# A change to a kernel

A Trainium2 kernel in raw Bass. Each change is traced through the code before it is run; then its result is given, and at the end why.

## The inputs

From the reference program:

~~~python
D_MODEL = 1024
BATCH = 1
SEQ = 512
DEPTH = 1
D_MIX = D_MODEL
N_HEADS_A = 8
HEAD_DIM_A = 64
D_A = N_HEADS_A * HEAD_DIM_A
N_IDX_HEADS = 8
IDX_DIM = 32
TOPK_MAX = 256
Q_BLOCK = 128
N_HEADS_M = 4
HEAD_DIM_M = 128
D_M = N_HEADS_M * HEAD_DIM_M
CONV_K = 4
CHUNK = 64
N_GROUPS = 4
EXPERTS_PER_GROUP = 8
N_EXPERTS = N_GROUPS * EXPERTS_PER_GROUP
TOP_K_EXPERTS = 2
D_EXPERT = 256
D_PLE = 256
LN_EPS = 1e-5
NEG_BIG = -1e30
DEEPNORM_ALPHA = (2.0 * DEPTH) ** 0.25
DEEPNORM_BETA = (8.0 * DEPTH) ** -0.25
IN_SPLITS = (D_A, D_A, D_A, N_IDX_HEADS * IDX_DIM, IDX_DIM, N_IDX_HEADS, D_M, D_M, D_M, D_M, N_HEADS_M, N_HEADS_M)
D_IN_PROJ = 3 * D_A + N_IDX_HEADS * IDX_DIM + IDX_DIM + N_IDX_HEADS + 4 * D_M + 2 * N_HEADS_M
kernel_name = 'hymba_dsa_mlstm_hiermoe_deepnorm'
~~~

The reference program's inputs, by name, type and shape:

~~~text
x: float32 [1, 512, 1024]
p: float32 [1, 1, 512, 256]
w_in: float32 [1, 1024, 3888]
b_igate: float32 [1, 4]
b_fgate: float32 [1, 4]
conv_w: float32 [1, 4, 1024]
conv_b: float32 [1, 1024]
gn_w: float32 [1, 512]
w_out: float32 [1, 1024, 1024]
ln1_g: float32 [1, 1024]
ln1_b: float32 [1, 1024]
router_group_w: float32 [1, 1024, 4]
router_group_b: float32 [1, 4]
router_expert_w: float32 [1, 1024, 32]
router_expert_b: float32 [1, 32]
expert_w_gate: float32 [1, 32, 1024, 256]
expert_w_up: float32 [1, 32, 1024, 256]
expert_w_down: float32 [1, 32, 256, 1024]
ln2_g: float32 [1, 1024]
ln2_b: float32 [1, 1024]
ple_gate_w: float32 [1, 1024, 1024]
ple_proj_w: float32 [1, 256, 1024]
~~~

## The kernel

This version passes the check below. Parts that the changes do not touch are left out, as marked.

~~~python
import concourse.bass as bass
from concourse import mybir
from contextlib import ExitStack
F32 = mybir.dt.float32
F32R = mybir.dt.float32r
BF16 = mybir.dt.bfloat16
I32 = mybir.dt.int32
ALU = mybir.AluOpType
ACT = mybir.ActivationFunctionType
AXX = mybir.AxisListType.X
P = 128
SEQ, DM = 512, 1024
NT, NK = SEQ // P, DM // P
# ... lines 14 to 26 left out
PW = NK * P
WIDE = 3 * P
NE, EG, GROUPS = 32, 8, 4
DE = 256
BLOCKS = SEQ // P
GW = 2048
EW = 3 * GW
SLOTS = 4
SEATS = 64
WIDES = 8
ORDER = [0, 1, 2, 3, 4, 8, 9, 5, 10, 11, 6, 12, 13, 7] + list(range(14, NE))
ITEM = [(n, 2 * r + q if r < WIDES else r + WIDES) for n, r in enumerate(ORDER) for q in range(2 if r < WIDES else 1)]
ITEMS = len(ITEM)
# ... lines 40 to 45 stand in the diff
TAKEN = -3.0e38
def hybrid_layer(nc, d, out, x1_dram, pair_dram):
    ctx = ExitStack()
    with ctx:
        def sb(name, shape, dt=F32):
            return ctx.enter_context(nc.sbuf_tensor(name, shape, dt))
        def sem(name):
            return ctx.enter_context(nc.semaphore(name))
        raw = sb("raw", [P, 12 * PW])
        res = sb("res", [P, NT * DM])
        y = sb("y", [P, NT, DM])
        pa = sb("pa", [P, 9536])
# ... lines 58 to 71 left out
        row_got, row_put = sb("row_got", [P, ITEMS], I32), sb("row_put", [P, ITEMS], I32)
        order = sb("order", [P, NE], I32)
        most = sb("most", [P, 1], I32)
        with ExitStack() as shared:
            w_hi = shared.enter_context(nc.sbuf_tensor("w_hi", [P, 6 * PW], F32R))
            w_lo = shared.enter_context(nc.sbuf_tensor("w_lo", [P, 6 * PW], F32R))
            a_hi = shared.enter_context(nc.sbuf_tensor("a_hi", [P, NK, SEQ], F32R))
            a_lo = shared.enter_context(nc.sbuf_tensor("a_lo", [P, NK, SEQ], F32R))
        slots = sb("slots", [P, 12 * PW])
        rows_x = sb("rows_x", [P, 2 * NK * SEQ])
        bank = [ctx.enter_context(nc.psum_tensor(f"bank{i}", [P, 512], F32)) for i in range(8)]
        proj_bank = bank[0:2]
        score_bank = bank[2:4]
        turn_bank, attn_bank = bank[4], bank[5]
        lstm_bank = bank[6:8]
        turned_1 = [bank[4], bank[0], bank[5], bank[1], bank[6], bank[2], bank[7], bank[3]]
        turned_2 = bank[0:4]
        gu_bank = [bank[0], bank[6]]
        index_bank = [bank[2], bank[3], bank[5], bank[7]]
        x_raw = res[:, :].rearrange("p (k t) -> p k t", k=NK)
        RAWS = 2
        wide_raw = raw[:, RAWS * PW:RAWS * PW + NK * WIDE]
        scratch = raw[:, RAWS * PW + NK * WIDE:12 * PW]
        index_hi, index_lo = (m[:, 3 * PW:3 * PW + SMALL * SEQ].rearrange("p (a t) -> p a t", a=SMALL)
                              for m in (w_hi, w_lo))
        at16 = 3 * PW + SMALL * SEQ
        w16_hi, w16_lo = (m[:, at16:at16 + PW].rearrange("p (k c) -> p k c", k=NK) for m in (w_hi, w_lo))
# ... lines 99 to 101 left out
        SO = [None, 0, 256, 640]
# ... lines 103 to 118 left out
        def take(n):
            at[0] += n
            return pa[:, at[0] - n:at[0]]
# ... lines 122 to 136 left out
        row_inv = small[:, 16:24].rearrange("p (t h) -> p t h", h=2)
        best = small[:, 24:48].rearrange("p (b n) -> p b n", b=3)
        den = small[:, 48:52]
        den_inv = small[:, 52:56]
        stats = small[:, 56:80].rearrange("p (s c) -> p s c", s=NT)
# ... lines 142 to 148 stand in the diff
        r_bias = take(36)
        one_g, eq_g, dif_g = [take(NT * GROUPS).rearrange("p (t g) -> p t g", t=NT) for _ in range(3)]
        one_e = [take(NT * EG).rearrange("p (t e) -> p t e", t=NT) for _ in range(2)]
        e_log, eq_e = [take(NT * EG).rearrange("p (t e) -> p t e", t=NT) for _ in range(2)]
        picked = take(NT * NE).rearrange("p (t e g) -> p t e g", t=NT, e=EG)
# ... lines 154 to 163 left out
        token, tile_256, col_key, sort_base, half_row = take(1), take(2 * NT), take(ITEMS), take(NE), take(1)
# ... lines 165 to 173 left out
        y_flat = y[:, :, :].rearrange("p t c -> p (t c)")
        HD = DM // 2
        x_got = [y_flat[:, i * HD:(i + 1) * HD] for i in range(4)]
        xt = [rows_x[:, i * HD:(i + 1) * HD] for i in range(2)]
        y_out = [rows_x[:, (2 + i) * HD:(3 + i) * HD] for i in range(4)]
        ht = rows_x[:, 6 * HD:6 * HD + P]
        spare = 6 * HD + P
# ... lines 181 to 186 stand in the diff
            return raw[:, 2 * GW + t * 2 * DM:2 * GW + (t + 1) * 2 * DM].rearrange("p (k c) -> p k c", k=2)
        wr_raw = y_flat[:, GW + 1024:GW + 1024 + NK * 36].rearrange("p (k c) -> p k c", k=NK)
        stat8 = small[:, 0:48].rearrange("p (t c) -> p t c", t=NT)
        mv8 = small[:, 48:56].rearrange("p (t c) -> p t c", t=NT)
# ... lines 191 to 196 stand in the diff
        s_x = [sem(f"s_x{c}") for c in range(4)]
        s_const = sem("s_const")
        s_w16 = sem("s_w16")
        s_raw = [sem(f"s_raw{i}") for i in range(RAWS)]
        s_xhi, s_xlo = sem("s_xhi"), sem("s_xlo")
# ... lines 202 to 222 left out
        s_quarter = [sem(f"s_quarter{q}") for q in range(4)]
# ... lines 224 to 230 left out
        s_x1t, s_x1hi, s_x1lo = sem("s_x1t"), sem("s_x1hi"), sem("s_x1lo")
        s_rc = sem("s_rc")
        s_wr, s_wrs, s_rp, s_rt, s_ra = sem("s_wr"), sem("s_wrs"), sem("s_rp"), sem("s_rt"), sem("s_ra")
        s_rb = sem("s_rb")
# ... lines 235 to 241 stand in the diff
        s_put = [sem(f"s_put{a}") for a in range(4)]
        s_block = sem("s_block")
        s_xt, s_xv = sem("s_xt"), sem("s_xv")
        s_silu, s_h, s_th, s_ht = sem("s_silu"), sem("s_h"), sem("s_th"), sem("s_ht")
# ... lines 246 to 252 stand in the diff
        UNIT = [(3 - i % 3, i % 4 + 4 * (i // 12)) for i in range(3 * HI_)]
        def kind(n):
            return (None, n) if n < SMALL else ((n - SMALL) // STEPS, (n - SMALL) % STEPS)
        def step_no(g, j):
            return SMALL + g * STEPS + j
# ... lines 258 to 269 left out
        def group(m, q):
            return m[:, q * GW:(q + 1) * GW].rearrange("p (u c) -> p u c", u=4)
        OSLOT = [1, 2, 0, 1]
        ORAW = [0, GW, 8192, 8192 + GW]
# ... lines 274 to 276 left out
        def expert_blocks(eng, run):
            run(0, 0, 0)
            fullest = eng.value_load(most[0:1, 0:1], min_val=0, max_val=SEQ)
            with eng.If(fullest > P):
                with eng.Fori(1, SEQ // SEATS) as b:
                    run(b, b * NE + ITEMS - NE, b * NE - NE)
        def wait_count(eng, sem_, value):
            if isinstance(value, int) and value <= 0:
                return
            eng.wait_ge(sem_, value)
            if not isinstance(value, int) and eng in (nc.sync, nc.gpsimd):
                eng.sem_inc(s_idle, 1)
# ... lines 289 to 295 stand in the diff
            for e in range(SLOTS):
                step(e, e, e)
            with eng.Fori(1, NE // SLOTS - 1) as i:
                for s in range(SLOTS):
                    step(SLOTS * i + s, s, None)
            for e in range(NE - SLOTS, NE):
                step(e, e % SLOTS, e)
        block = ctx.enter_context(nc.Block())
        @block.sync
        def _(sp):
            for c in range(4):
                sp.dma_start(x_raw[:, 2 * c:2 * c + 2, :], d["xT"][:, 2 * c:2 * c + 2, :]).then_inc(s_x[c], 16)
                if c == 0:
                    sp.dma_start(raw[:, 0:PW], d["w_in"][0, :, :]).then_inc(s_raw[0], 16)
# ... lines 310 to 313 left out
            for i in range(1, NPIECE):
# ... lines 315 to 317 left out
                sp.dma_start(raw[:, r * PW:(r + 1) * PW], d["w_in"][i, :, :]).then_inc(s_raw[r], 16)
# ... lines 319 to 327 left out
            for q in range(4):
                sp.dma_start(raw[:, ORAW[q]:ORAW[q] + GW], d["w_out"][OUT_Q[q], :, :]).then_inc(s_quarter[q], 16)
# ... lines 330 to 338 left out
            def load(e, s, q):
                src = d["w_exp"][bass.ds(e, 1), :, q * GW:(q + 1) * GW].rearrange("a p c -> p (a c)")
                sp.dma_start(pieces[s][q], src).then_inc(s_ew[s][q], 16)
            def first_items():
                sp.wait_ge(s_olo, 2)
                for q in range(3):
                    load(0, 0, q)
                for q in range(3):
                    if q:
                        sp.wait_ge(s_olo, 2 + q)
                    load(1, 1, q)
# ... lines 350 to 353 left out
                for s in (2, 3):
                    for q in range(2):
                        load(s, s, q)
                sp.wait_ge(s_rp, 2)
                for s in (2, 3):
                    load(s, s, 2)
                sp.dma_start(ln_g, d["ln2_g"].partition_broadcast(P)).then_inc(s_lnw2, 16)
                sp.dma_start(ln_b, d["ln2_b"].partition_broadcast(P)).then_inc(s_lnw2, 16)
                sp.dma_start(p_raw, d["pT"]).then_inc(s_pr, 16)
                sp.dma_start(proj_raw, d["ple_proj"]).then_inc(s_pw, 16)
                sp.wait_ge(s_rows, 3)
                before = None
                for n in range(SLOTS, NE):
                    e = sp.value_load(order[0:1, ORDER[n]:ORDER[n] + 1], min_val=0, max_val=NE - 1)
                    for q in range(2):
                        if n >= RINGS:
                            sp.wait_ge(s_gu, 2 * LAST[n - RINGS] + q + 1)
                        load(e, n % RINGS, q)
                    if n > RINGS:
                        sp.wait_ge(s_dn, LAST[n - RINGS - 1] + 1)
                    if n > SLOTS:
                        load(before, (n - 1) % RINGS, 2)
# ... lines 376 to 420 stand in the diff
            g = nc.gpsimd
            g.memset(w_hi[:, at16:at16 + PW].bitcast(F32), 0.0).then_inc(s_pad, 1)
            g.memset(w_lo[:, at16:at16 + PW].bitcast(F32), 0.0).then_inc(s_pad, 1)
            g.memset(ident[:, :], 0.0).then_inc(s_setup, 1)
# ... lines 425 to 443 left out
            def split(i):
                pool.wait_ge(s_whi, i + 1)
                r = i % RAWS
                g.tensor_tensor(ring(w_lo, i), raw[:, r * PW:(r + 1) * PW], ring(w_hi, i).bitcast(F32),
                                ALU.subtract).then_inc(s_wlo, 1)
            def split_wide(grp):
                pool.wait_ge(s_widehi, grp + 1)
                g.tensor_tensor(wide(w_lo), wide_raw, wide(w_hi).bitcast(F32), ALU.subtract).then_inc(s_widelo, 1)
# ... lines 452 to 481 left out
            def split_out(q):
                pool.wait_ge(s_ohi, q + 1)
                g.tensor_tensor(group(w_lo, OSLOT[q]), raw[:, ORAW[q]:ORAW[q] + GW].rearrange("p (u c) -> p u c", u=4),
                                group(w_hi, OSLOT[q]).bitcast(F32), ALU.subtract).then_inc(s_olo, 1)
# ... lines 486 to 497 left out
            g.iota(col_key[:, 0:FIXED].rearrange("p (e q) -> p e q", q=2), pattern=[[EG, SLOTS], [1, 2]], base=0,
                   channel_multiplier=0, **flags).then_inc(s_rc, 1)
            for e in range(SLOTS):
                g.memset(sort_base[:, e:e + 1], float(NE - 1 - e + (SLOTS - e) * 2 ** 15)).then_inc(s_rc, 1)
            g.iota(sort_base[:, SLOTS:NE], pattern=[[-1, NE - SLOTS]], base=NE - 1 - SLOTS, channel_multiplier=0,
# ... lines 503 to 521 left out
            def scatter(T, s, c):
                wait_count(pool, s_outa, T + 1)
                g.indirect_dma_start(out=pair_halves,
                                     out_offset=bass.IndirectOffsetOnAxis(ap=row_put[:, c:c + 1], axis=0),
                                     in_=y_out[s], in_offset=None,
                                     bounds_check=4 * SEQ - 1, oob_is_err=False).then_inc(s_put[s], 16)
            def run(b, base, first):
# ... lines 529 to 544 left out
                        scatter(base + i - 1, (i - 1) % 4, column[i - 1])
                scatter(base + items - 1, (items - 1) % 4, column[items - 1])
                for s in range(4):
                    wait_count(pool, s_got[s], 4 * (base + items))
                for s in range(4):
# ... lines 550 to 566 stand in the diff
            def round_piece(i):
                if i >= RING:
                    act.wait_ge(s_proj, step_of(i - RING) + 1)
                r = i % RAWS
                act.wait_ge(s_raw[r], 16 * (i // RAWS + 1))
                a.activation(ring(w_hi, i), raw[:, r * PW:(r + 1) * PW], ACT.Copy).then_inc(s_whi, 1)
            def round_wide(grp):
# ... lines 574 to 576 left out
                a.activation(wide(w_hi), wide_raw, ACT.Copy).then_inc(s_widehi, 1)
            def evacuate(n):
                act.wait_ge(s_proj, n + 1)
                grp, j = kind(n)
                src = proj_bank[n % 2]
                if grp is None:
                    a.activation(index_hi[:, j, :], src[:, :], ACT.Copy).then_inc(s_evac, 1)
                    return
                par = grp % 2
                if j == 0:
# ... lines 587 to 590 left out
                    a.activation(q_t[:, par, :], src[:, :], ACT.Identity, scale=q_scale[:, grp:grp + 1])\
                        .then_inc(s_evac, 1)
                elif j == 1:
                    a.activation(k_t[:, par, :], src[:, :], ACT.Copy).then_inc(s_evac, 1)
                elif j < TALL:
                    if grp >= 1:
                        act.wait_ge(s_cacc, 8 * grp)
                    a.activation(pre[:, j - 2, 3:515], src[:, :], ACT.Copy).then_inc(s_evac, 1)
                else:
# ... lines 600 to 604 left out
                    a.activation(v_a[:, par, t, :], src[:, 0:P], ACT.Copy)
                    a.activation(v_m[:, par, t, 0:P], src[:, P:2 * P], ACT.Copy)
                    a.activation(o_m[:, par, t, :], src[:, 2 * P:WIDE], ACT.Tanh, scale=0.5).then_inc(s_evac, 1)
# ... lines 608 to 635 left out
            def lstm_hidden(h):
# ... lines 637 to 639 left out
                for half in range(2):
                    a.activation(hidden[:, 2 * half:2 * half + 2, :],
                                 lstm_bank[half][:, 0:258].rearrange("p (s c) -> p s c", s=2), ACT.Copy)\
# ... lines 643 to 664 left out
            def round_x(c):
                act.wait_ge(s_x[c], 16)
                a.activation(a_hi[:, 2 * c:2 * c + 2, :], x_raw[:, 2 * c:2 * c + 2, :], ACT.Copy).then_inc(s_xhi, 1)
# ... lines 668 to 674 left out
            a.activation(w16_hi.rearrange("p k (g c) -> p k g c", g=4)[:, :, :, 0:4],
                         w16.rearrange("p k (g c) -> p k g c", g=4), ACT.Copy).then_inc(s_w16s, 1)
# ... lines 677 to 693 left out
            def round_out(q):
                act.wait_ge(s_quarter[q], 16)
# ... lines 696 to 699 left out
                a.activation(group(w_hi, OSLOT[q]), raw[:, ORAW[q]:ORAW[q] + GW].rearrange("p (u c) -> p u c", u=4),
                             ACT.Copy).then_inc(s_ohi, 1)
            for j in range(NG):
                work(NG, j)
                for i in (2 * j, 2 * j + 1):
# ... lines 705 to 707 left out
                    a.activation(a_hi[:, TURNS[i], :], proj_bank[i % 2][:, :], ACT.Copy).then_inc(s_yhi, 1)
# ... lines 709 to 712 left out
            a.activation(w_hi[:, WR_AT:3 * GW], wr_raw.rearrange("p k c -> p (k c)"), ACT.Copy).then_inc(s_wrs, 1)
            def copy_logits(half):
                act.wait_ge(s_rp, half + 1)
                c = slice(half * 2 * P, (half + 1) * 2 * P)
                a.activation(logit_rows[:, c], bank[4][0:36, c], ACT.Copy).then_inc(s_ra, 1)
            for u in range(2 * NT):
                t, half = u // 2, u % 2
                act.wait_ge(s_x1t, u + 1)
                a.activation(a_hi[:, 4 * half:4 * half + 4, t * P:(t + 1) * P],
                             turned_1[u][:, :].rearrange("p (k c) -> p k c", k=4), ACT.Copy).then_inc(s_x1hi, 1)
                if u == 5:
                    copy_logits(0)
            copy_logits(1)
            act.wait_ge(s_rt, RT_GROUP)
            a.activation(dif_g, dif_g, ACT.Exp).then_inc(s_ra, 1)
            act.wait_ge(s_rt, RT_SECOND)
# ... lines 729 to 735 stand in the diff
                wait_count(act, s_h, T)
                a.activation(silu_g, gu_bank[par][:, 0:P], ACT.Silu).then_inc(s_silu, 1)
            def put_out(T, s):
# ... lines 739 to 744 stand in the diff
                        silu(T, T % 2)
# ... lines 746 to 751 stand in the diff
                    if known != 0:
                        put_out(base + e - 1, (s - 1) % 4)
# ... lines 754 to 776 stand in the diff
                    round_gate(2)
                act.wait_ge(s_x2t, u + 1)
                a.activation(a_hi[:, 4 * half:4 * half + 4, t * P:(t + 1) * P],
                             turned_2[u % 4][:, :].rearrange("p (k c) -> p k c", k=4), ACT.Copy).then_inc(s_x2hi, 1)
            round_gate(3)
# ... lines 782 to 789 stand in the diff
            for c in range(4):
                dve.wait_ge(s_xhi, c + 1)
                v.tensor_tensor(a_lo[:, 2 * c:2 * c + 2, :], x_raw[:, 2 * c:2 * c + 2, :],
                                a_hi[:, 2 * c:2 * c + 2, :].bitcast(F32), ALU.subtract).then_inc(s_xlo, 1)
            dve.wait_ge(s_w16s, 1)
            w16_parts = [m.rearrange("p k (g c) -> p k g c", g=4)[:, :, :, 0:4] for m in (w16_lo, w16_hi)]
            v.tensor_tensor(w16_parts[0], w16.rearrange("p k (g c) -> p k g c", g=4), w16_parts[1].bitcast(F32),
                            ALU.subtract).then_inc(s_w16s, 1)
            def index_low(n):
                dve.wait_ge(s_evac, n + 1)
                v.tensor_tensor(index_lo[:, n, :], proj_bank[n % 2][:, :], index_hi[:, n, :].bitcast(F32),
                                ALU.subtract).then_inc(s_ilo, 1)
# ... lines 802 to 821 left out
            def gate_rows():
                dve.wait_ge(s_row_a, 2)
                v.scalar_tensor_tensor(out=f_row, in0=f_row, scalar=0.0, in1=c_row, op0=ALU.min,
                                       op1=ALU.subtract).then_inc(s_row_v, 1)
# ... lines 826 to 828 left out
                v.tensor_tensor(i_row, i_row, c_row, ALU.subtract).then_inc(s_row_v, 1)
# ... lines 830 to 852 left out
            def top_keys():
                dve.wait_ge(s_fut, 3)
                n = 0
                for r in range(TOPK // 8):
                    for b in range(1, NT):
                        src = (score if r == 0 else left)[:, SO[b]:SO[b] + (b + 1) * P]
                        if r:
                            dve.wait_ge(s_top, 6 * (r - 1) + 3 + b)
                        v.max(best[:, b - 1, :], src).then_inc(s_top, 1)
                    for b in range(1, NT):
                        src = (score if r == 0 else left)[:, SO[b]:SO[b] + (b + 1) * P]
                        dve.wait_ge(s_top, 6 * r + b)
                        v.match_replace(left[:, SO[b]:SO[b] + (b + 1) * P], best[:, b - 1, :], src, TAKEN)\
# ... lines 866 to 884 left out
            def mask_scores(g, u):
# ... lines 886 to 890 left out
                v.tensor_tensor_reduce(out=masked[:, U % 2, 0:n], in0=score_bank[U % 2][:, 0:n],
                                       in1=mdist[:, MO[b]:MO[b] + n], scale=1.0, scalar=-3.0e38,
                                       op0=ALU.subtract, op1=ALU.max,
# ... lines 894 to 949 left out
            def lstm_out(h):
# ... lines 951 to 978 left out
                for t in range(NT):
                    step(v.tensor_scalar(hid[:, t, :], hid[:, t, :], mean_var[:, t, 0:1], rstd[:, t:t + 1],
                                         ALU.subtract, ALU.mult))
# ... lines 982 to 1018 left out
            for j in range(NG):
                work(NG, j)
                for i in (2 * j, 2 * j + 1):
# ... lines 1022 to 1025 left out
                    v.tensor_tensor(a_lo[:, k, :], proj_bank[i % 2][:, :], a_hi[:, k, :].bitcast(F32),
                                    ALU.subtract).then_inc(s_ylo, 1)
            def residual(t, half):
                r = mine[:, t, half * 512:(half + 1) * 512]
                v.scalar_tensor_tensor(out=r, in0=r, scalar=ALPHA, in1=bank[4 * (1 - half) + t][:, :],
# ... lines 1031 to 1039 left out
            def norm_apply(t, done):
                m = mine[:, t, :]
                v.scalar_tensor_tensor(out=m, in0=m, scalar=mv8[:, t, 0:1], in1=ln_g, op0=ALU.subtract,
# ... lines 1043 to 1046 left out
            def turned_low(u, banks, hi, lo):
                t, half = u // 2, u % 2
                dve.wait_ge(hi, u + 1)
                v.tensor_tensor(a_lo[:, 4 * half:4 * half + 4, t * P:(t + 1) * P],
                                banks[u % len(banks)][:, :].rearrange("p (k c) -> p k c", k=4),
                                a_hi[:, 4 * half:4 * half + 4, t * P:(t + 1) * P].bitcast(F32), ALU.subtract)\
                    .then_inc(lo, 1)
            def norm_tiles(prepare, ready, done, weights, banks, hi, lo):
                for t in range(NT + 1):
                    if t < NT:
                        prepare(t)
                    if t:
                        if t == 1:
                            dve.wait_ge(weights, 32)
# ... lines 1061 to 1068 left out
            v.tensor_tensor(w_lo[:, WR_AT:3 * GW], wr_raw.rearrange("p k c -> p (k c)"),
                            w_hi[:, WR_AT:3 * GW].bitcast(F32), ALU.subtract).then_inc(s_wrs, 1)
# ... lines 1071 to 1102 left out
            step(v.tensor_tensor(logit, bank[0][:, 0:NT * 36].rearrange("p (t c) -> p t c", t=NT),
# ... lines 1104 to 1107 left out
            step(v.tensor_tensor(dif_g, g_logit, spread(col[0], GROUPS), ALU.subtract))
# ... lines 1109 to 1123 left out
            step(v.tensor_tensor(col[5], col[0], col[2], ALU.subtract))
# ... lines 1125 to 1143 left out
            places_of = bank[6][:, 0:NT * NE].rearrange("p (t e) -> p t e", t=NT)
# ... lines 1145 to 1174 left out
            def rows(c0, c1):
                count = c1 - c0
                low, high = bank[7][:, 0:count], bank[7][:, count:2 * count]
# ... lines 1178 to 1193 left out
            counts = bank[6][:, NT * NE:(NT + 1) * NE]
# ... lines 1195 to 1197 left out
            for r in range(NE // 8):
                settle()
                src = sort_left if r else sort_key
                step(v.max(sorted_key[:, 8 * r:8 * r + 8], src))
                if r < NE // 8 - 1:
                    settle()
                    step(v.match_replace(sort_left, sorted_key[:, 8 * r:8 * r + 8], src, -1.0))
# ... lines 1205 to 1214 left out
            step(v.tensor_tensor(col_key[:, FIXED:2 * WIDES].rearrange("p (e q) -> p e q", q=2),
                                 order_8[:, SLOTS:WIDES].unsqueeze(2).broadcast_to([P, WIDES - SLOTS, 2]),
                                 col_key[:, 0:2].unsqueeze(1).broadcast_to([P, WIDES - SLOTS, 2]), ALU.add))
            step(v.tensor_copy(col_key[:, 2 * WIDES:ITEMS], order_8[:, WIDES:NE]))
            settle()
            columns(FIXED, ITEMS)
            values(found, NE)
            dve.wait_ge(s_tabp, 2)
            rows(FIXED, ITEMS)
# ... lines 1224 to 1236 left out
            def tokens(T, par):
                dve.wait_ge(s_xt, T + 1)
                wait_count(dve, s_gu, 2 * T - 2)
                v.tensor_copy(xt[par], bank[2 + par][:, :]).then_inc(s_xv, 1)
            def copy_hidden(T):
                dve.wait_ge(s_th, T + 1)
                v.tensor_copy(ht, bank[1][:, 0:P]).then_inc(s_ht, 1)
# ... lines 1244 to 1247 left out
            def run(b, base, first):
                if isinstance(b, int):
                    tokens(0, 0)
                    for T in range(ITEMS):
                        if T:
                            copy_hidden(T - 1)
                        if T + 1 < ITEMS:
# ... lines 1255 to 1260 stand in the diff
                def step(e, s, known):
                    if known != 0:
                        copy_hidden(base + e - 1)
                    if known != NE - 1:
                        tokens(base + e + 1, 1 - s % 2)
                    product(base + e, s % 2)
# ... lines 1267 to 1276 stand in the diff
                dve.wait_ge(s_pair[t], 16)
                for k in range(2):
                    dve.wait_ge(s_r2, NT + 2 * t + k)
                    v.scalar_tensor_tensor(out=mine[:, t, :], in0=pair_of(t)[:, k, :], scalar=gate_w[k][:, t:t + 1],
# ... lines 1281 to 1285 left out
            norm_tiles(expert_sum, s_rs2, s_ln2, s_lnw2, turned_2, s_x2hi, s_x2lo)
            dve.wait_ge(s_ghi, 4)
            v.tensor_tensor(group(w_lo, OSLOT[3]), y_flat[:, GW:2 * GW].rearrange("p (u c) -> p u c", u=4),
                            group(w_hi, OSLOT[3]).bitcast(F32), ALU.subtract).then_inc(s_glo3, 1)
# ... lines 1290 to 1296 stand in the diff
        @block.tensor
        def _(pe):
            t_ = nc.tensor
            def three(o, lh, ll, rh, rl, first, last):
                t_.matmul(o, lh, rh, start=first, stop=False)
                t_.matmul(o, lh, rl, start=False, stop=False)
                return t_.matmul(o, ll, rh, start=False, stop=last)
            def project(n):
# ... lines 1305 to 1311 left out
                if i is not None:
                    pe.wait_ge(s_wlo, i + 1)
                    wh, wl = (ring(m, i).rearrange("p (k c) -> p k c", k=NK) for m in (w_hi, w_lo))
                    for k in range(NK):
                        if n == 0 and k % 2 == 0:
                            pe.wait_ge(s_xlo, k // 2 + 1)
                        mm = three(o[:, :], wh[:, k, :], wl[:, k, :], a_hi[:, k, :], a_lo[:, k, :],
                                   k == 0, k == NK - 1)
                else:
                    pe.wait_ge(s_widelo, grp + 1)
                    wh, wl = (wide(m).rearrange("p (k c) -> p k c", k=NK) for m in (w_hi, w_lo))
                    t = j - TALL
                    for k in range(NK):
                        mm = three(o[:, 0:WIDE], a_hi[:, k, t * P:(t + 1) * P], a_lo[:, k, t * P:(t + 1) * P],
                                   wh[:, k, :], wl[:, k, :], k == 0, k == NK - 1)
                mm.then_inc(s_proj, 1)
            def gates_a():
                pe.wait_ge(s_w16s, 2)
                for k in range(NK):
                    mm = three(lstm_bank[0][:, :], w16_hi[:, k, :], w16_lo[:, k, :], a_hi[:, k, :], a_lo[:, k, :],
                               k == 0, k == NK - 1)
                mm.then_inc(s_gate_p, 1)
            def gates_turn():
                pe.wait_ge(s_setup, 16)
                pe.wait_ge(s_gate_e, 1)
                for t in range(NT):
                    mm = t_.transpose(turn_bank[:, t * WIDX:(t + 1) * WIDX], w_rows[:, t * P:(t + 1) * P],
                                      ident[0:WIDX, 0:WIDX])
                mm.then_inc(s_row_p, 1)
            def gates_b():
                pe.wait_ge(s_row_v, 10)
                for t in range(NT):
                    mm = t_.transpose(lstm_bank[0][:, t * HM:(t + 1) * HM], i_row[:, t * P:(t + 1) * P],
# ... lines 1345 to 1347 left out
                for t in range(NT):
                    mm = t_.transpose(lstm_bank[0][:, 16 + t * HM:16 + (t + 1) * HM], g_row[:, t * P:(t + 1) * P],
                                      ident[0:HM, 0:HM])
                mm.then_inc(s_col_p, 1)
            def index_scores():
                pe.wait_ge(s_ilo, SMALL)
                for first in range(0, 3 * HI_, 4):
                    for part in range(3):
                        for n in range(first, first + 4):
# ... lines 1357 to 1362 left out
                            mm = t_.matmul(index_bank[n % 4][:, 0:(b + 1) * P], q, k, start=part == 0, stop=part == 2)
                            if part == 2:
                                mm.then_inc(s_idx, 1)
            def qk(g, u):
# ... lines 1367 to 1374 left out
                t_.matmul(score_bank[U % 2][:, 0:(b + 1) * P], q_t[rows, g % 2, b * P:(b + 1) * P],
                          k_t[rows, g % 2, 0:(b + 1) * P], start=True, stop=True).then_inc(s_qk, 1)
            def turn(g, u):
# ... lines 1378 to 1381 left out
                for s in range(b + 1):
                    mm = t_.transpose(turn_bank[:, s * P:(s + 1) * P], prob[:, U % 2, s * P:(s + 1) * P], ident[:, :])
                mm.then_inc(s_turn, 1)
            def pv(g, u):
# ... lines 1386 to 1392 left out
                for s in range(b + 1):
                    mm = t_.matmul(o, prob_t[:, U % 2, s * P:(s + 1) * P], v_a[:, g % 2, s, hh * DA:(hh + 1) * DA],
                                   start=s == 0, stop=s == b)
                mm.then_inc(s_pv, 1)
            def lstm_broadcast(h):
# ... lines 1398 to 1401 left out
                t_.matmul(lstm_bank[1][:, :], sel_head[:, h, :], nega_row, start=True, stop=True).then_inc(s_gbc, 1)
            def lstm_qk(h, b):
# ... lines 1404 to 1411 left out
                t_.matmul(lstm_bank[b % 2][:, 0:SEQ - b * P], qk_m[:, 1, b * P:(b + 1) * P], qk_m[:, 0, b * P:SEQ],
                          start=True, stop=True).then_inc(s_mqk, 1)
            def lstm_num(h):
                pe.wait_ge(s_mw, 4 * (h + 1))
                pe.wait_ge(s_evac, step_no(h, STEPS - 1) + 1)
                for t in range(NT):
                    o = lstm_bank[t // 2][:, (t % 2) * 129:(t % 2 + 1) * 129]
                    for s in range(t + 1):
                        mm = t_.matmul(o, weight[:, LO_[s] + (t - s) * P:LO_[s] + (t - s + 1) * P],
# ... lines 1421 to 1456 left out
            def turn_y(i):
# ... lines 1458 to 1461 left out
                for t in range(NT):
                    mm = t_.transpose(proj_bank[i % 2][:, t * P:(t + 1) * P], y[:, t, k * P:(k + 1) * P], ident[:, :])
# ... lines 1464 to 1469 left out
            def token_major(q, t, place):
                o = bank[4 + t if q < 2 else t]
                wh, wl = group(w_hi, OSLOT[place]), group(w_lo, OSLOT[place])
                for kk in range(4):
                    k = 4 * (q % 2) + kk
                    mm = three(o[:, :], a_hi[:, k, t * P:(t + 1) * P], a_lo[:, k, t * P:(t + 1) * P],
# ... lines 1476 to 1496 left out
            def turn_tile(t, banks, done, low):
                for half in range(2):
# ... lines 1499 to 1501 left out
                    for k in range(4):
                        mm = t_.transpose(banks[u % len(banks)][:, k * P:(k + 1) * P],
                                          mine[:, t, (4 * half + k) * P:(4 * half + k + 1) * P], ident[:, :])
                    mm.then_inc(done, 1)
            wr_hi = w_hi[:, WR_AT:3 * GW].rearrange("p (k c) -> p k c", k=NK)
            wr_lo = w_lo[:, WR_AT:3 * GW].rearrange("p (k c) -> p k c", k=NK)
            def route(half):
                pe.wait_ge(s_x1lo, 4 * half + 4)
                c = slice(half * 2 * P, (half + 1) * 2 * P)
                for k in range(NK):
                    mm = three(bank[4][0:36, c], wr_hi[:, k, :], wr_lo[:, k, :], a_hi[:, k, c], a_lo[:, k, c],
                               k == 0, k == NK - 1)
                mm.then_inc(s_rp, 1)
            def turn_logits(half):
                pe.wait_ge(s_ra, half + 1)
                for t in (2 * half, 2 * half + 1):
                    mm = t_.transpose(bank[0][:, t * 36:(t + 1) * 36], logit_rows[:, t * P:(t + 1) * P],
# ... lines 1519 to 1530 left out
            def places():
                pe.wait_ge(s_cho, 1)
                pe.wait_ge(s_rc, 15)
                for t in range(NT):
                    for s in range(t + 1):
                        t_.matmul(bank[6][:, t * NE:(t + 1) * NE], tri[:, :] if s == t else ones[:, :], chosen[:, s, :],
                                  start=s == 0, stop=s == t)
                for s in range(NT):
                    mm = t_.matmul(bank[6][:, NT * NE:(NT + 1) * NE], ones[:, :], chosen[:, s, :], start=s == 0,
# ... lines 1540 to 1542 left out
            def tables(ready, count):
                pe.wait_ge(s_tb, ready)
                for kt in range(2 * NT):
                    for first in (0, SEATS):
                        mm = t_.matmul(bank[7][first:first + SEATS, 0:2 * count], seat[:, kt, :],
                                       vals[:, kt, 0:2 * count], start=kt == 0, stop=kt == 2 * NT - 1)
                mm.then_inc(s_tabp, 1)
            def turn_tokens(T, s):
                pe.wait_ge(s_got[s], arrived(T, s, 4))
                for c in range(4):
                    mm = t_.transpose(bank[2 + s % 2][:, c * P:(c + 1) * P], x_got[s][:, c * P:(c + 1) * P], ident[:, :])
                mm.then_inc(s_xt, 1)
            def gate_up(T, par, full, s):
                pe.wait_ge(s_xv, T + 1)
                for q in range(2):
                    pe.wait_ge(s_ew[s][q], full)
                    for c in range(4):
                        at_ = c * P + q * SEATS
                        for f in range(2):
                            mm = t_.matmul(gu_bank[par][f * SEATS:(f + 1) * SEATS, 0:2 * P], xt[par][:, at_:at_ + SEATS],
                                           expert_rows(s, q)[:, c, f * 2 * P:(f + 1) * 2 * P],
                                           start=q == 0 and c == 0, stop=q == 1 and c == 3)
                    mm.then_inc(s_gu, 1)
            def turn_hidden(T):
                pe.wait_ge(s_h, T + 1)
                t_.transpose(bank[1][:, 0:P], h_buf, ident[:, :]).then_inc(s_th, 1)
            def down(T, par, full, s):
                pe.wait_ge(s_ht, T + 1)
                pe.wait_ge(s_ew[s][2], full)
                wait_count(pe, s_outa, T - 1)
                for f in range(2):
                    for half in range(2):
                        mm = t_.matmul(bank[4 + par][half * SEATS:(half + 1) * SEATS, :], ht[:, f * SEATS:(f + 1) * SEATS],
                                       expert_rows(s, 2)[:, 2 * half + f, :], start=f == 0, stop=f == 1)
                mm.then_inc(s_dn, 1)
            def run(b, base, first):
                if isinstance(b, int):
# ... lines 1580 to 1582 left out
                    for T in range(ITEMS):
                        n = ITEM[T][0]
                        gate_up(T, T % 2, landed(n), n % RINGS)
                        if T:
                            turn_hidden(T - 1)
                        if T + 1 < ITEMS:
                            turn_tokens(T + 1, (T + 1) % 4)
                        if T:
                            n = ITEM[T - 1][0]
# ... lines 1592 to 1621 stand in the diff
                pe.wait_ge(s_x2lo, 2 * t + 2)
                for q in (2 * half, 2 * half + 1):
                    pe.wait_ge(*((s_glo, q + 1) if q < 3 else (s_glo3, 1)))
                    mm = token_major(q, t, q)
                mm.then_inc(s_gt, 1)
# ... lines 1627 to 1634 left out
def layout(x, p, w_in, b_igate, b_fgate, conv_w, conv_b, gn_w, w_out, ln1_g, ln1_b, router_group_w, router_group_b,
# ... lines 1636 to 1644 left out
    def experts(gate, up, down):
        gu = np.stack([w.reshape(NE, NK, P, 2, P) for w in (gate, up)], axis=4).transpose(0, 2, 1, 3, 4, 5)
        dn = down.reshape(NE, 2, P, 2, 512).transpose(0, 2, 3, 1, 4)
        return np.concatenate([gu.reshape(NE, P, 2 * GW), dn.reshape(NE, P, GW)], axis=2)
# ... lines 1649 to 1651 left out
    pieces = [qi[:, 0:P], qi[:, P:2 * P], np.concatenate([ki] * 4, axis=1)]
    for g in range(NG):
        pieces += [m[:, g * P:(g + 1) * P] for m in (qa, ka, qm, km)]
    wides = [np.concatenate([m[:, g * P:(g + 1) * P] for m in (va, vm, om)], axis=1) for g in range(NG)]
    cw, cb = np.asarray(conv_w)[0], np.asarray(conv_b)[0]
    return {
        "xT": rows(np.asarray(x)[0].T),
        "w_in": np.stack([rows(w).reshape(P, PW) for w in pieces]),
# ... lines 1660 to 1668 left out
        "ple_gate": halves(np.asarray(ple_gate_w)[0], 2),
        "ple_proj": halves(np.asarray(ple_proj_w)[0], 1).transpose(1, 0, 2).reshape(P, GW),
# ... lines 1671 to 1676 left out
def kernel(**inputs):
# ... lines 1678 to 1687 left out
    out = nc.dram_tensor("out_dram", (SEQ, DM), _mybir.dt.float32, kind="ExternalOutput").ap()
    x1 = nc.dram_tensor("x1_dram", (SEQ, DM), _mybir.dt.float32, kind="Internal").ap()
    pairs = nc.dram_tensor("pair_dram", (2 * SEQ, DM), _mybir.dt.float32, kind="Internal").ap()
    hybrid_layer(nc, views, out, x1, pairs)
    r = _run(nc, [arrays], core_ids=[0])
    return r.results[0]["out_dram"].reshape(1, SEQ, DM)
~~~

## The check

Each version is built for the chip and then run in the instruction-level simulator with its race detector on. The run must end, and the outputs must be finite and agree with the reference within bounds. A version can fail by a data race, a semaphore race, a deadlock, NaN or inf, wrong values, a read of memory that it has not written, or a refusal by the build. The simulator fills memory that was never written with NaN and refuses most reads of bytes that still belong to an earlier tile. The race detector takes semaphore waits and drains, with what follows from them, as order. Queue order serves between TensorE's matmuls and transposes, except in the row-tile case below; on another engine it does not order a compute instruction's write after an earlier compute instruction's read, whatever the distance. It also counts as data races, when nothing orders them, two engines on one PSUM bank and 32-partition quadrant, reads included; two matmuls from different row tiles of one tiling mode into one bank and quadrant; and two Pool instructions in which different Q7 cores both read or both write the same 16 partitions, the cores being counted from each operand's start partition. A wait on an engine's compute instruction covers its earlier compute instructions. Most reads of SBUF or PSUM bytes last written under another tensor's name are refused, padding included.

## Change 1, to the kernel above

~~~diff
--- before.py
+++ after.py
@@ -40,6 +40,7 @@
 LAST = [max(i for i in range(ITEMS) if ITEM[i][0] == n) for n in range(NE)]
 FIXED = 2 * SLOTS
 RINGS = 5
+LATER = 2
 USED = [len(range(s, NE, RINGS)) for s in range(RINGS)]
 SKIP = 8192
 BIG = 1.0e30
@@ -142,7 +143,7 @@
         mean_var = small[:, 80:88].rearrange("p (s c) -> p s c", s=NT)
         rstd = small[:, 88:92]
         minus_half = small[:, 92:96]
-        ple = pa[:, 0:4096].rearrange("p (t c) -> p t c", t=NT)
+        ple = raw[:, 0:4096].rearrange("p (t c) -> p t c", t=NT)
         ln_g, ln_b = pa[:, 4096:5120], pa[:, 5120:6144]
         at[0] = 6144
         logit = take(NT * 36).rearrange("p (t c) -> p t c", t=NT)
@@ -181,6 +182,7 @@
         pieces = [[t[:, o + q * GW:o + (q + 1) * GW] for q in range(3)]
                   for t, o in ((raw, 0), (raw, EW), (slots, 0), (slots, EW))]
         pieces.append([rows_x[:, spare:spare + GW], rows_x[:, spare + GW:spare + 2 * GW], y_flat[:, GW:2 * GW]])
+        gate_raw = [pieces[SLOTS][0], pieces[SLOTS][1], y_flat[:, 0:GW], y_flat[:, GW:2 * GW]]
         def expert_rows(s, q):
             return pieces[s][q].rearrange("p (u c) -> p u c", u=4)
         def pair_of(t):
@@ -191,6 +193,7 @@
         rs8 = small[:, 56:60]
         ve8 = small[:, 60:64]
         gate_w = [small[:, 64:68], small[:, 68:72]]
+        sig = pa[:, 0:4096].rearrange("p (t c) -> p t c", t=NT)
         proj_raw = pa[:, 0:GW]
         p_raw = pa[:, GW:GW + 1024].rearrange("p (k t) -> p k t", k=2)
         WR_AT = 3 * GW - NK * 36
@@ -235,7 +238,7 @@
         s_cho, s_pos, s_most = sem("s_cho"), sem("s_pos"), sem("s_most")
         s_tb, s_tabp, s_rows = sem("s_tb"), sem("s_tabp"), sem("s_rows")
         s_pr = sem("s_pr")
-        s_pw, s_phi, s_plo, s_pp, s_pev = sem("s_pw"), sem("s_phi"), sem("s_plo"), sem("s_pp"), sem("s_pev")
+        s_pw, s_pp, s_pev = sem("s_pw"), sem("s_pp"), sem("s_pev")
         s_ew = [[sem(f"s_ew{a}{q}") for q in range(3)] for a in range(SLOTS)] + [s_x[1:4]]
         s_gu, s_dn = sem("s_gu"), sem("s_dn")
         s_got = [sem(f"s_got{a}") for a in range(SLOTS)]
@@ -246,7 +249,6 @@
         s_outa = sem("s_outa")
         s_pair = [sem(f"s_pair{t}") for t in range(NT)]
         s_ghi, s_glo, s_glo3, s_gt = sem("s_ghi"), sem("s_glo"), sem("s_glo3"), sem("s_gt")
-        s_landed = sem("s_landed")
         s_r2, s_bn2, s_ve2, s_rs2, s_ln2 = [sem(n) for n in ("s_r2", "s_bn2", "s_ve2", "s_rs2", "s_ln2")]
         s_x2t, s_x2hi, s_x2lo = sem("s_x2t"), sem("s_x2hi"), sem("s_x2lo")
         s_sig, s_mix, s_out = sem("s_sig"), sem("s_mix"), sem("s_out")
@@ -289,7 +291,7 @@
         def landed(n):
             return 16 * (n // RINGS + 1) + (16 if n % RINGS == SLOTS else 0)
         def landed_later(first, e, s):
-            return arrived(first + e, s, SLOTS) + 16 * USED[s]
+            return arrived(first + e, s % LATER, LATER) + 16 * USED[s % LATER]
         def arrived(T, par, ring):
             return 16 // ring * (T - par) + 16
         def block_items(eng, step):
@@ -376,45 +378,49 @@
                     before = e
                 sp.wait_ge(s_dn, LAST[NE - RINGS - 1] + 1)
                 load(before, (NE - 1) % RINGS, 2)
+                for q in range(2):
+                    sp.wait_ge(s_gu, 2 * LAST[NE - 3] + q + 1)
+                    sp.dma_start(gate_raw[q], d["ple_gate"][q, :, :]).then_inc(s_quarter[q], 16)
                 sp.wait_ge(s_gu, 2 * ITEMS)
                 sp.wait_ge(s_dn, ITEMS)
+                for s in range(4):
+                    sp.wait_ge(s_put[s], 4 * ITEMS)
             def run(b, base, first):
                 if isinstance(b, int):
                     first_items()
                     return
-                for s in range(SLOTS):
+                for s in range(LATER):
                     for q in range(3):
                         load(s, s, q)
                 def ahead(e, s, known):
                     for q in range(2):
                         wait_count(sp, s_gu, 2 * (base + e) + q + 1)
-                        load(e + SLOTS, s, q)
+                        load(e + LATER, s, q)
                     if known != 0:
                         wait_count(sp, s_dn, base + e)
-                        load(e + SLOTS - 1, (s - 1) % SLOTS, 2)
-                for e in range(SLOTS):
+                        load(e + LATER - 1, (s - 1) % LATER, 2)
+                for e in range(LATER):
                     ahead(e, e, e)
-                with sp.Fori(1, NE // SLOTS - 1) as i:
-                    for s in range(SLOTS):
-                        ahead(SLOTS * i + s, s, None)
-                wait_count(sp, s_dn, base + NE - SLOTS)
-                load(NE - 1, SLOTS - 1, 2)
+                with sp.Fori(1, NE // LATER - 1) as i:
+                    for s in range(LATER):
+                        ahead(LATER * i + s, s, None)
+                wait_count(sp, s_dn, base + NE - LATER)
+                load(NE - 1, LATER - 1, 2)
                 wait_count(sp, s_gu, 2 * (base + NE))
                 wait_count(sp, s_dn, base + NE)
+                for s in range(4):
+                    wait_count(sp, s_put[s], 4 * (base + NE))
             expert_blocks(sp, run)
-            for q in range(2):
-                sp.dma_start(raw[:, q * GW:(q + 1) * GW], d["ple_gate"][q, :, :]).then_inc(s_quarter[q], 16)
-            sp.wait_ge(s_landed, 1)
             for t in range(NT):
                 sp.dma_start(pair_of(t), pair_dram.rearrange("(k t p) c -> t p k c", k=2, p=P)[t, :, :, :])\
                     .then_inc(s_pair[t], 16)
             for q in range(2, 4):
-                sp.dma_start(y_flat[:, (q - 2) * GW:(q - 1) * GW], d["ple_gate"][q, :, :]).then_inc(s_quarter[q], 16)
+                sp.dma_start(gate_raw[q], d["ple_gate"][q, :, :]).then_inc(s_quarter[q], 16)
             for u in range(2 * NT):
                 half, t = u // NT, u % NT
                 sp.wait_ge(s_mix, 2 * u + 2)
                 sp.dma_start(out[t * P:(t + 1) * P, half * 512:(half + 1) * 512],
-                             raw[:, t * DM + half * 512:t * DM + (half + 1) * 512]).then_inc(s_out, 16)
+                             sig[:, t, half * 512:(half + 1) * 512]).then_inc(s_out, 16)
             sp.wait_ge(s_out, 16 * 2 * NT)
         @block.gpsimd
         def _(pool):
@@ -550,17 +556,11 @@
                     wait_count(pool, s_put[s], 4 * (base + items))
                 g.sem_inc(s_block, 1)
             expert_blocks(pool, run)
-            g.sem_inc(s_landed, 1)
-            def split_gate(q):
-                pool.wait_ge(s_ghi, q + 1)
-                src = raw[:, q * GW:(q + 1) * GW] if q < 2 else y_flat[:, (q - 2) * GW:(q - 1) * GW]
-                g.tensor_tensor(group(w_lo, OSLOT[q]), src.rearrange("p (u c) -> p u c", u=4),
-                                group(w_hi, OSLOT[q]).bitcast(F32), ALU.subtract).then_inc(s_glo, 1)
-            split_gate(0)
-            split_gate(1)
             for t in range(NT):
                 inverse(t, s_ve2, s_rs2)
-            split_gate(2)
+            pool.wait_ge(s_ghi, 3)
+            g.tensor_tensor(group(w_lo, OSLOT[2]), gate_raw[2].rearrange("p (u c) -> p u c", u=4),
+                            group(w_hi, OSLOT[2]).bitcast(F32), ALU.subtract).then_inc(s_glo, 1)
         @block.scalar
         def _(act):
             a = nc.scalar
@@ -729,7 +729,7 @@
             a.activation(col[5], col[5], ACT.Exp).then_inc(s_ra, 1)
             def ple_out(u):
                 act.wait_ge(s_pp, u + 1)
-                a.activation(ple[:, u // 2, (u % 2) * 512:(u % 2 + 1) * 512], bank[u % 4][:, :], ACT.Copy)\
+                a.activation(ple[:, u // 2, (u % 2) * 512:(u % 2 + 1) * 512], bank[u][:, :], ACT.Copy)\
                     .then_inc(s_pev, 1)
             def silu(T, par):
                 act.wait_ge(s_gu, 2 * T + 2)
@@ -739,6 +739,12 @@
                 act.wait_ge(s_dn, T + 1)
                 wait_count(act, s_put[s], arrived(T - 4, s, 4))
                 a.activation(y_out[s], bank[4 + s % 2][:, :], ACT.Copy).then_inc(s_outa, 1)
+            def round_gate(q):
+                act.wait_ge(s_quarter[q], 32)
+                if q == 3:
+                    act.wait_ge(s_gt, NT)
+                a.activation(group(w_hi, OSLOT[q]), gate_raw[q].rearrange("p (u c) -> p u c", u=4), ACT.Copy)\
+                    .then_inc(s_ghi, 1)
             def run(b, base, first):
                 if isinstance(b, int):
                     for T in range(ITEMS):
@@ -746,6 +752,8 @@
                         if T:
                             put_out(T - 1, (T - 1) % 4)
                     put_out(ITEMS - 1, (ITEMS - 1) % 4)
+                    round_gate(0)
+                    round_gate(1)
                     return
                 def step(e, s, known):
                     silu(base + e, s % 2)
@@ -754,23 +762,9 @@
                 block_items(act, step)
                 put_out(base + NE - 1, 3)
             expert_blocks(act, run)
-            def round_gate(q):
-                act.wait_ge(s_quarter[q], 32)
-                if q == 3:
-                    act.wait_ge(s_gt, NT)
-                src = raw[:, q * GW:(q + 1) * GW] if q < 2 else y_flat[:, (q - 2) * GW:(q - 1) * GW]
-                a.activation(group(w_hi, OSLOT[q]), src.rearrange("p (u c) -> p u c", u=4), ACT.Copy)\
-                    .then_inc(s_ghi, 1)
-            act.wait_ge(s_pr, 16)
-            a.activation(a_hi[:, 0:2, :], p_raw, ACT.Copy).then_inc(s_phi, 1)
-            act.wait_ge(s_pw, 16)
-            a.activation(w_hi[:, 0:GW], proj_raw, ACT.Copy).then_inc(s_phi, 1)
-            round_gate(0)
-            act.wait_ge(s_plo, 2)
             for u in range(2 * NT):
-                if u == 4:
-                    round_gate(1)
                 ple_out(u)
+            act.wait_ge(s_glo, 2)
             for u in range(2 * NT):
                 t, half = u // 2, u % 2
                 if u == 4:
@@ -782,8 +776,8 @@
             for u in range(2 * NT):
                 half, t = u // NT, u % NT
                 act.wait_ge(s_gt, u + 1)
-                a.activation(raw[:, t * DM + half * 512:t * DM + (half + 1) * 512],
-                             bank[4 * (1 - half) + t][:, :], ACT.Sigmoid).then_inc(s_sig, 1)
+                a.activation(sig[:, t, half * 512:(half + 1) * 512], bank[4 * (1 - half) + t][:, :], ACT.Sigmoid)\
+                    .then_inc(s_sig, 1)
         @block.vector
         def _(dve):
             v = nc.vector
@@ -1255,6 +1249,10 @@
                             tokens(T + 1, (T + 1) % 2)
                         product(T, T % 2)
                     copy_hidden(ITEMS - 1)
+                    for q in range(2):
+                        dve.wait_ge(s_ghi, q + 1)
+                        v.tensor_tensor(group(w_lo, OSLOT[q]), gate_raw[q].rearrange("p (u c) -> p u c", u=4),
+                                        group(w_hi, OSLOT[q]).bitcast(F32), ALU.subtract).then_inc(s_glo, 1)
                     return
                 later_tables(b)
                 tokens(base, 0)
@@ -1267,10 +1265,6 @@
                 block_items(dve, step)
                 copy_hidden(base + NE - 1)
             expert_blocks(dve, run)
-            dve.wait_ge(s_phi, 1)
-            v.tensor_tensor(a_lo[:, 0:2, :], p_raw, a_hi[:, 0:2, :].bitcast(F32), ALU.subtract).then_inc(s_plo, 1)
-            dve.wait_ge(s_phi, 2)
-            v.tensor_tensor(w_lo[:, 0:GW], proj_raw, w_hi[:, 0:GW].bitcast(F32), ALU.subtract).then_inc(s_plo, 1)
             for t in range(NT):
                 v.tensor_scalar(mine[:, t, :], mine[:, t, :], ALPHA, None, ALU.mult).then_inc(s_r2, 1)
             def expert_sum(t):
@@ -1290,7 +1284,7 @@
             for u in range(2 * NT):
                 half, t = u // NT, u % NT
                 dve.wait_ge(s_sig, u + 1)
-                o = raw[:, t * DM + half * 512:t * DM + (half + 1) * 512]
+                o = sig[:, t, half * 512:(half + 1) * 512]
                 v.tensor_tensor(o, o, ple[:, t, half * 512:(half + 1) * 512], ALU.mult).then_inc(s_mix, 1)
                 dve.wait_ge(s_mix, 2 * u + 1)
                 v.tensor_tensor(o, o, mine[:, t, half * 512:(half + 1) * 512], ALU.add).then_inc(s_mix, 1)
@@ -1592,30 +1586,31 @@
                             down(T - 1, (T - 1) % 2, landed(n), n % RINGS)
                     turn_hidden(ITEMS - 1)
                     down(ITEMS - 1, (ITEMS - 1) % 2, landed(NE - 1), (NE - 1) % RINGS)
+                    pe.wait_ge(s_outa, ITEMS)
                     return
                 tables(TB_FIXED + TB_REST + TB_BLOCK * (b - 1) + 4, NE)
                 turn_tokens(base, 0)
                 def step(e, s, known):
-                    gate_up(base + e, s % 2, landed_later(first, e, s), s)
+                    gate_up(base + e, s % 2, landed_later(first, e, s), s % LATER)
                     if known != 0:
                         turn_hidden(base + e - 1)
                     if known != NE - 1:
                         turn_tokens(base + e + 1, (s + 1) % 4)
                     if known != 0:
-                        down(base + e - 1, 1 - s % 2, landed_later(first, e - 1, (s - 1) % SLOTS), (s - 1) % SLOTS)
+                        down(base + e - 1, 1 - s % 2, landed_later(first, e - 1, (s - 1) % SLOTS), (s - 1) % LATER)
                 block_items(pe, step)
                 turn_hidden(base + NE - 1)
-                down(base + NE - 1, 1, landed_later(first, NE - 1, SLOTS - 1), SLOTS - 1)
+                down(base + NE - 1, 1, landed_later(first, NE - 1, SLOTS - 1), LATER - 1)
+                wait_count(pe, s_outa, base + NE)
             expert_blocks(pe, run)
-            pe.wait_ge(s_plo, 2)
+            pe.wait_ge(s_pr, 16)
+            pe.wait_ge(s_pw, 16)
+            weights = proj_raw.rearrange("p (u c) -> p u c", u=4)
             for u in range(2 * NT):
                 t, half = u // 2, u % 2
-                if u >= 4:
-                    pe.wait_ge(s_pev, u - 3)
                 for k in range(2):
-                    mm = three(bank[u % 4][:, :], a_hi[:, k, t * P:(t + 1) * P], a_lo[:, k, t * P:(t + 1) * P],
-                               group(w_hi, 0)[:, 2 * half + k, :], group(w_lo, 0)[:, 2 * half + k, :],
-                               k == 0, k == 1)
+                    mm = t_.matmul(bank[u][:, :], p_raw[:, k, t * P:(t + 1) * P], weights[:, 2 * half + k, :],
+                                   start=k == 0, stop=k == 1)
                 mm.then_inc(s_pp, 1)
             pe.wait_ge(s_pev, 2 * NT)
             def gate_half(t, half):
~~~

### Trace

1. Hunks in order.
 - `LATER = 2`: ring depth for later blocks.
 - `ple` moves from `pa[:, 0:4096]` to `raw[:, 0:4096]`; the new `sig` takes `pa[:, 0:4096]`.
 - `gate_raw`: q0 and q1 in `rows_x` from `spare`, q2 in `y_flat[:, 0:GW]`, q3 in `y_flat[:, GW:2*GW]`.
 - `s_phi`, `s_plo` and `s_landed` are removed.
 - `landed_later` uses `s % LATER`.
 - SP: gate halves 0 and 1 load inside `first_items`; waits on `s_put` replace `s_landed`; later blocks load two slots; outputs leave from `sig`.
 - Pool: splits of q0 and q1 go, that of q2 stays after `inverse`.
 - ACT: `round_gate` moves; 0 and 1 run at the end of the first block; `ple_out` reads `bank[u]`.
 - DVE: splits q0 and q1 into `w_lo`; the PLE splits go.
 - PE: plain fp32 matmul on `p_raw` and `weights` into eight banks; waits on `s_outa`.

2. Addresses. `raw` has 12*1024 = 12288 columns. Slot 0 is `raw[0:6144]`, slot 1 is `raw[6144:12288]`, slots 2 and 3 are in `slots`. `spare` = 6*512+128 = 3200, so `gate_raw[0]` is `rows_x[3200:5248]` and `gate_raw[1]` is `rows_x[5248:7296]`, inside 2*8*512 = 8192. `pair_of(t)` is `raw[4096+2048t : 4096+2048(t+1)]`, ending at 12288. `ple` in `raw[0:4096]` is disjoint from it. `sig` in `pa[0:4096]` covers `proj_raw` (0:2048) and `p_raw` (2048:3072), and stops before `ln_g` at 4096.

3. Is slot 4 free when gate halves 0 and 1 load? With RINGS = 5, slot 4 serves n = 4, 9, 14, 19, 24, 29. NE-3 = 29, so its last reader is item LAST[29]. The load of q waits `s_gu >= 2*LAST[29]+q+1`, the increment on the gate_up matmul of piece q for that item. ITEMS = 8*2+24 = 40, LAST[29] = 37, so the waits are 75 and 76. Slot 4's third piece is `y_flat[GW:2GW]`, which `gate_raw[0]` and `gate_raw[1]` do not touch. Piece 2 of n = 29 is loaded before this point. The placement closes on those waits.

4. Are the counts on `s_quarter` right? The output weights added 16 each; the gate adds 16 more, giving 32. `round_gate` waits 32. The first increments were waited at 16 by `round_out`, long before, so only one DMA is in flight on each.

5. Do the waits in a second block disturb gate 0 and 1? Later blocks load `pieces[0]` and `pieces[1]`, both in `raw`. `gate_raw[0:2]` lies in `rows_x` beyond 3200, whereas `xt`, `y_out` and `ht` end at 3200. The splits write `group(w_hi, OSLOT[0]=1)` and `OSLOT[1]=2`, columns 2048:6144 of `w_hi` and `w_lo`. Do other live values use them? `w_hi` is declared inside `with ExitStack() as shared`, which ends before `slots` and `rows_x` are allocated. So `slots` and `rows_x` lie over `w_hi`, `w_lo`, `a_hi` and `a_lo`.

6. What overlays what, in columns? `w_hi` 6144, `w_lo` 6144, `a_hi` 4096, `a_lo` 4096, in that order: 20480. `slots` 12288 covers `w_hi` and `w_lo` exactly; `rows_x` 8192 covers `a_hi` and `a_lo`. Slot 2 = `slots[0:6144]` = `w_hi`; slot 3 = `w_lo`. So `round_gate(0)` and `round_gate(1)` at the end of the first block write the bytes of slot 2's pieces 1 and 2, and the DVE writes those of slot 3. This explains LATER = 2: later blocks use only slots 0 and 1 in `raw`.

7. Have slots 2 and 3 been read for the last time when ACT rounds? n = 27 uses slot 2 (27%5 = 2), n = 28 slot 3, n = 29 slot 4, n = 30 slot 0, n = 31 slot 1. Their items are 35, 36, 37, 38, 39. ACT calls `put_out(39)`, which waits `s_dn >= 40`; PE has completed every matmul of the block by then. DVE waits `s_ghi`, which follows ACT's wait. SP's loads into slots 2 and 3 landed before PE's `landed` waits, which precede those matmuls. The overwrite closes.

8. Does a read meet another tensor's name? `w_hi` columns are rewritten as `w_hi` before they are read as `w_hi`: ACT writes them, DVE reads `w_hi` after `s_ghi`. `gate_raw[0]` is written under `rows_x` and read under it. ACT's x2 loop later writes `a_hi` and DVE's `turned_low` writes `a_lo`, which lie over `rows_x` and hence over `gate_raw[0]` and `gate_raw[1]`. `a_hi` is `rows_x[0:4096]`, `a_lo` is `rows_x[4096:8192]`. `gate_raw[0]` spans both. ACT's `a_hi` writes now follow `act.wait_ge(s_glo, 2)`, so DVE's reads of `gate_raw[0]` and `[1]` are finished. ACT's own reads in `round_gate` precede: DVE waited on `s_ghi` 2 and then raised `s_glo` to 2, so they are ordered. DVE's `turned_low` follows ACT's `s_x2hi`.

9. `a_hi` also overlays `y_out`, `xt` and `ht`. `y_out` (1024:3072) is read by Pool's scatter DMAs. Does something order ACT's write after them? SP waits `s_put[s] >= 4*ITEMS = 160` per ring, and ITEMS/4*16 = 160 is the full count. SP then issues the pair loads; DVE waits `s_pair`, sums, norms, PE turns, and ACT waits `s_x2t`. The order runs through. `xt` and `ht` are read by PE before `s_x2t`. This closes for block one.

10. Later-block counts. `arrived(T, par, 2)` = 8*(T-par)+16. For e = 0, s = 0, `first` = 0 at b = 1: 16+16*USED[0]. USED[0] = len(0,5,..,30) = 7; USED[1] = 7 (1,..,31). Slot 0 has seven loads in block one per piece, so the eighth gives 128 = 16+112. At e = 2, s = 2: arrived(2, 0, 2) = 32, giving 144, the ninth. At e = 3: par 1, 8*2+16 = 32. `first` = b*NE-NE is 32 at b = 2: 8*32+16 = 272 = 16*17, and block 1 made 16 loads, so the 17th. It matches.

11. SP's loop by hand. Two initial loads, then `for e in range(2): ahead(e, e, e)`: e = 0 loads experts 2, pieces 0 and 1, after `s_gu` of item 0. e = 1: waits `s_gu` of item 1, loads expert 3 into slot 1; then `s_dn >= base+1`, loads expert 2 piece 2 into slot 0. Fori 1 to NE//2-1 = 15 covers i = 1..14, e = 2..29; e = 29 loads expert 31. Finally `load(31, 1, 2)` after `s_dn >= base+30`, covering item 29. Pieces per slot: 16 each. Each load meets a wait for its prior reader. `wait_count` with `base` an expression is handled as elsewhere.
   Deadlock? PE at e = 2 needs pieces 0 and 1 after gate_up(0), then `down(1)`, then `down(2)` needs piece 2 loaded after `s_dn` base+1. SP asks `s_gu` of item 1 before that; PE raises it earlier. At e = 3 PE needs expert 3's gate, loaded after `s_gu` of item 1 only. No cycle.

12. PE's `step` uses `s % LATER`; `(s-1)%SLOTS` for s = 0 is 3, and 3%2 = 1, the slot of e-1. `down` passes `par = 1-s%2`. The final `landed_later(first, 31, 3)` = 8*(31-1)+16+112 = 368 = 16*23; 7+16 = 23. Right. Initial loads of a later block write slots 0 and 1 after the previous block's full `s_gu` and `s_dn` waits.

13. `expert_blocks`: if later blocks run, does Pool or others use `w_lo`/`w_hi` columns, i.e. `slots`? Later blocks read only slots 0 and 1. `later_tables` is left out; `y_flat[0:2048]` is `x_got` and untouched by q0 and q1.

14. PLE matmul. Operands `p_raw` and `weights` are in `pa`, plain F32, filled by DMAs waited at `s_pr` 16 and `s_pw` 16, directly by PE. Output [128,512] fp32 fits a bank. Both operands are F32, the mix is even. K = 128 partitions, layouts `(k t)` 2x512 and 4x512 agree with the former use. Are `p_raw` and `proj_raw` in `pa[0:3072]` undisturbed through the blocks? They sat there, loaded in the same place, before and were read at the same later point. `sig` writes them only after `s_gt`, which PE raises after those matmuls.

15. Banks 0 to 7 in the PLE matmuls. Previous users: ACT on 4 and 5 (`put_out`), closed by `pe.wait_ge(s_outa, ITEMS)`; gu banks 0 and 6 read by ACT silu and by DVE `product`; bank 1 by DVE `copy_hidden`; banks 2 and 3 by DVE `tokens`; bank 7 by DVE `rows`. PE's last `down` waits `s_ht >= T+1`, after DVE's `copy_hidden(39)`, which follows DVE's `product` in order; `s_outa` covers silu. All reads close, bank 7 included, since the DVE reads the tables before `product`. In later blocks `wait_count(pe, s_outa, base+NE)` does the same.

16. Bank reuse after PLE. `turned_2` is banks 0..3, behind `pe.wait_ge(s_pev, 2*NT)`. Gate matmuls use banks 4+t and t; ACT's `ple_out` reads are earlier by the same wait, and the reads of `turned_2` by `pe.wait_ge(s_x2lo, 2 * t + 2)` in `gate_half`.

17. `ple` write into `raw[0:4096]` by ACT: slot 0's readers are PE's; `s_pp` comes from PE after them, on a wait covering earlier ones. DMA loads into slot 0 landed before PE's reads. In later blocks likewise. DVE reads `ple` after `s_sig`, an ACT increment after `ple_out`. Closed.

18. q2 and q3. SP's load of q2 into `y_flat[0:GW]` over `x_got`, and q3 into `y_flat[GW:2GW]`, over slot 4's piece 2: SP has waited `s_dn >= 40`, covering PE's readers of both; Pool's gathers landed before PE's turns. Were later gathers padded with out-of-bounds rows? Their count is met by PE's `s_got`. `OSLOT[2] = 0` writes `w_hi[0:2048]`; formerly this held the PLE weights, now slot 2 piece 0, dead. `round_gate(2)` runs after `s_glo` 2, in the x2 loop. Its other tenant is none.

19. `s_glo` has now two incrementers: DVE for 1 and 2, Pool for 3. Can Pool's raise 1 or 2 early? Pool waits `s_ghi >= 3`; ACT's third rounding comes after `act.wait_ge(s_glo, 2)`. So Pool's increment follows both DVE ones. PE's waits 1, 2, 3 are each met by one increment. `s_ghi` comes only from ACT.

20. Pool's `inverse` now precedes `split_gate(2)` as before. Does ACT's `s_glo` wait stall the norms? DVE raises it within its first block. `round_gate(3)` waits `s_gt >= NT`, after half 0, needing q0 and q1 only. No cycle.

21. Removal of `s_landed`: SP's pair reads of DRAM need the scatters landed. Block one: 160 per ring. Later: `4*(base+NE)` with base = 40 at b = 1 is 288 = 16*18, and 10+8 = 18 scatters per ring. Good. x1-side `mine` reads by DVE stay. DVE's `s_r2` scale of `mine` is unchanged; the former gathers use `x1_dram`.

22. `sig` writes over `pa[0:4096]`: formerly `ple` sat here, with earlier tenants dead by then. The DMA out waits `s_mix` 2u+2, one chunk each. The DVE splits take two SBUF inputs, both at partition 0. Output to F32R is rounded, as the neighbouring splits are. SBUF use does not grow.

23. Forecast. The riskiest new access is the early rounding of the gate into `w_hi`, over expert slot 2; `act.wait_ge(s_dn, T + 1)` at T = 39 and the two-slot later ring close it. The second is the two-engine `s_glo`, ordered by ACT's wait. Plain fp32 matmul for PLE loses no accuracy against the split form. Left-out lines (`later_tables`, the tail of `product`) carry the remaining doubt. A pass is expected.

Verdict before the run: it passes the check (chance of passing: 77 in 100).

### Result

The version passed the check. It also gave the right result on a Trainium2 chip.

## Why change 1 passed

A near version failed with a data race:

~~~text
PsumBankConflict: PSUM bank conflict (core 0): PE WRITE(bank4) and the earlier Activation READ(bank4) both use PSUM bank 4, partitions 0-31, and nothing orders them: the earlier instruction is Activation instruction #278 and engine PE is only synchronized with Activation instructions through #277.
Prior Instruction I-2730 : ACT Activation wait:S[s_put2]>=144 out=[dt.float32@rows_x_set+2048:[[8192, 128], [1, 512]]] in=[dt.float32@bank4_set:[[512, 128], [1, 512]], 0, 1, 0] func=ActivationFunctionType.Copy  update:S[s_outa]++1
[cut]
~~~

From that version to this one:

~~~diff
--- before.py
+++ after.py
@@ -1587,4 +1587,5 @@
                     turn_hidden(ITEMS - 1)
                     down(ITEMS - 1, (ITEMS - 1) % 2, landed(NE - 1), (NE - 1) % RINGS)
+                    pe.wait_ge(s_outa, ITEMS)
                     return
                 tables(TB_FIXED + TB_REST + TB_BLOCK * (b - 1) + 4, NE)
@@ -1601,4 +1602,5 @@
                 turn_hidden(base + NE - 1)
                 down(base + NE - 1, 1, landed_later(first, NE - 1, SLOTS - 1), LATER - 1)
+                wait_count(pe, s_outa, base + NE)
             expert_blocks(pe, run)
             pe.wait_ge(s_pr, 16)
~~~

The easiest break was the reuse of PSUM banks 4 and 5. The PLE matmul now writes `bank[u][:, :]` for u from 0 to 7, where it used `bank[u % 4]`. `put_out` reads `bank[4 + s % 2]`, so ACT may still be draining the last expert outputs.

The near version's message pins one such read. Its ACT instruction waits `S[s_put2]>=144` and writes `rows_x_set+2048`, which is `y_out[2]`. `arrived(T - 4, 2, 4)` = 144 gives T = 38, so this is `put_out(38)` reading bank 4. The PE write is likely the u = 4 PLE matmul.

Without the added wait, PE's last bound on ACT outputs is `wait_count(pe, s_outa, T - 1)`: at T = 39 it asks for 38, through `put_out(37)`. The hidden path reaches `silu(39)`, which ACT issues just before `put_out(38)`; that agrees with PE being synchronized only one instruction short.

`pe.wait_ge(s_outa, ITEMS)` asks for 40 and covers `put_out(38)` and `put_out(39)`. `wait_count(pe, s_outa, base + NE)` does the same after a later block; the message does not concern that one, and whether the check ran it is not shown.

The rule that two engines on one bank and quadrant must be ordered is in the stated check, the message and the Trainium skill's PSUM page, which calls it a hardware error.

The trace in hindsight. The forecast was right. Step 15 decided it: "closed by `pe.wait_ge(s_outa, ITEMS)`" names the very line the near version lacks, and ACT on banks 4 and 5. Step 23 ranks the gate rounding over slot 2 as the riskiest access and does not name the bank reuse.

Steps 13 and 15 rested partly on left-out lines: `later_tables` and the body of `product`. Step 6 inferred from allocation order that `slots` and `rows_x` lie over the shared tensors. Step 23's remark that fp32 loses no accuracy was unproved; the pass shows only that the outputs stayed within the bounds for the tested inputs. The message concerns the first block; whether the later blocks of steps 10 to 12 were exercised is not shown.

To carry over. When a phase spreads its matmuls over more PSUM banks, check for each newly used bank that PE waits for the last reader of the preceding phase. A wait inside the loop that trails by two items, such as `s_outa` at `T - 1`, leaves the final reads uncovered.
